# A change to a kernel

A Trainium2 kernel in raw Bass. Each change is traced through the code before it is run; then its result is given, and at the end why.

## The inputs

From the reference program:

~~~python
D_MODEL = 1024
BATCH = 1
SEQ = 1024
DEPTH = 1
DEC_BATCH = 1
DEC_SEQ = 256
PAST_LEN = 128
HEAD_DIM = 64
N_Q_HEADS = 16
N_KV_HEADS = 4
GQA_GROUP = N_Q_HEADS // N_KV_HEADS
ATTN_WIDTH = N_Q_HEADS * HEAD_DIM
KV_WIDTH = N_KV_HEADS * HEAD_DIM
WINDOW = 128
BLOCK = 128
ROPE_THETA = 10000.0
SSM_HEADS = 8
SSM_HEAD_DIM = 64
SSM_INNER = SSM_HEADS * SSM_HEAD_DIM
SSM_GROUPS = 2
SSM_STATE = 128
SSM_CONV = 5
SSM_CHUNK = 128
XBC_WIDTH = SSM_INNER + 2 * SSM_GROUPS * SSM_STATE
DT_WIDTH = 2 * SSM_HEADS
N_MEM = 256
MEM_HEADS = 4
MEM_HEAD_DIM = 128
MEM_WIDTH = MEM_HEADS * MEM_HEAD_DIM
MIX_WIDTH = ATTN_WIDTH + SSM_INNER + MEM_WIDTH
IN_WIDTH = ATTN_WIDTH + 2 * KV_WIDTH + SSM_INNER + XBC_WIDTH + DT_WIDTH + MEM_WIDTH
D_FF = 2816
FFN_CONV = 3
EPS = 1e-6
kernel_name = "hymba_window_ssd_memory_encoder"
~~~

The reference program's inputs, by name, type and shape:

~~~text
x_prompt: float32 [1, 1024, 1024]
x_sample: float32 [1, 256, 1024]
mem_prompt: float32 [1, 256, 1024]
mem_sample: float32 [1, 256, 1024]
norm1_w: float32 [1, 1024]
w_in: float32 [1, 1024, 3600]
q_norm_w: float32 [1, 64]
k_norm_w: float32 [1, 64]
attn_sink: float32 [1, 16]
ssm_conv_w: float32 [1, 5, 1024]
ssm_conv_b: float32 [1, 1024]
ssm_dt_bias: float32 [1, 2, 8]
ssm_A_log: float32 [1, 2, 8]
ssm_D: float32 [1, 8]
ssm_norm_w: float32 [1, 512]
mem_norm_w: float32 [1, 1024]
w_mem_kv: float32 [1, 1024, 1024]
mq_norm_w: float32 [1, 128]
mk_norm_w: float32 [1, 128]
w_out: float32 [1, 2048, 1024]
norm2_w: float32 [1, 1024]
w_ffn_up: float32 [1, 1024, 5632]
ffn_conv_w: float32 [1, 3, 5632]
ffn_conv_b: float32 [1, 5632]
w_ffn_down: float32 [1, 2816, 1024]
~~~

## The kernel

This version passes the check below. Parts that the changes do not touch are left out, as marked.

~~~python
import concourse.bass as bass
from concourse import mybir
from contextlib import ExitStack
import numpy as np
FP32 = mybir.dt.float32
F32R = mybir.dt.float32r
ALU = mybir.AluOpType
ACT = mybir.ActivationFunctionType
AX = mybir.AxisListType
P = 128
D = 1024
KC = D // P
SEQ, DEC = 1024, 256
TP, TS = SEQ // P, DEC // P
NT = TP + TS
TOK = NT * P
NMT = 4
HQ, HKV, DH = 16, 4, 64
# ... lines 19 to 22 left out
NF = F // P
EPS = 1e-6
PW = 512
# ... lines 26 to 33 left out
class Bufs:
# ... lines 35 to 37 left out
    def sb(self, name, shape, dt=FP32):
        return self.ctx.enter_context(self.nc.sbuf_tensor(name, shape, dt))
    def ps(self, name, shape):
        return self.ctx.enter_context(self.nc.psum_tensor(name, shape, FP32))
    def sem(self, name):
        self.own.append(self.held.enter_context(self.nc.semaphore(name)))
        return self.own[-1]
    def sems(self, name, n):
        return [self.sem(f"{name}{i}") for i in range(n)]
# ... lines 47 to 81 left out
def norm_transpose(nc, tag, parts, ident_dram, src):
    tiles = sum(count for _, count, _, _ in parts)
    with ExitStack() as ctx:
        b = Bufs(nc, ctx)
        ident = b.sb(f"{tag}_ident", [P, P])
# ... lines 87 to 89 left out
        junk = b.sb(f"{tag}_junk", [P, 2, D])
# ... lines 91 to 153 left out
        def _(dve):
# ... lines 155 to 160 left out
            def low(t, s, hi, lo, t0):
                dve.wait_ge(hi_done, t + 1)
                cols = ds((t - t0) * P, P)
# ... lines 164 to 197 left out
def projections(nc, hi, lo, memory_tokens, w_in, w_mem, proj, k_twice, mem_proj, xbc_c, acs_rows, small, ident_dram, tri_dram,
                rope_dram, conv_dram, R):
    PIECES, RAW, BANKS = 4, 2, 7
# ... lines 201 to 208 left out
    with ExitStack() as ctx:
        b = Bufs(nc, ctx)
        raw = b.sb("pj_raw", [P, RAW, rows, PW])
# ... lines 212 to 217 left out
        ident = b.sb("pj_ident", [H2, H2])
# ... lines 219 to 230 left out
        w_hi_done, w_split = b.sem("pj_whid"), b.sem("pj_split")
# ... lines 232 to 234 left out
        taps_loaded, zeroed, tapped = b.sem("cv_const"), b.sem("cv_zero"), b.sem("cv_tap")
# ... lines 236 to 634 left out
        def _(act):
# ... lines 636 to 706 left out
            def turned_back(i):
# ... lines 708 to 716 left out
                a.activation(b_tok, b_ps, ACT.Copy).then_inc(S["b"], 1)
# ... lines 718 to 753 left out
        self.ident = b.sb("at_ident", [P, P])
# ... lines 755 to 773 left out
        self.ident = far("me_ident", [P, P])
# ... lines 775 to 786 left out
def attention(nc, proj, early, mem_proj, mem_early, ident_dram, mix_t):
    WIN = 3 * P
    with ExitStack() as ctx:
        b = Bufs(nc, ctx)
        ident, mask, k_two, v_sb, sinkb, q_raw = early.ident, early.mask, early.k_two, early.v, early.sink, early.q_raw
# ... lines 792 to 811 left out
        q_loaded, memory_loaded = b.sems("at_ql", 2), b.sem("me_early")
# ... lines 813 to 838 left out
        def _(pool):
            b.clear_previous(pool)
            g = nc.gpsimd
            def queries(t, s):
                pool.wait_ge(S["qhi"], t + 1)
                g.tensor_tensor(q_two[:, :, 1].bitcast(F32R), q_raw[:, s], q_two[:, :, 0],
                                ALU.subtract).then_inc(S["qlo"], 1)
# ... lines 846 to 854 left out
        def high(act, t, s):
# ... lines 856 to 859 left out
            nc.scalar.activation(q_two[:, :, 0].bitcast(F32R), q_raw[:, s], ACT.Copy).then_inc(S["qhi"], 1)
        def q_evac(act, s, c, n):
            act.wait_ge(S["x"], n)
            nc.scalar.activation(qt[:, s, 4 * c:4 * c + 4], x_ps[:, c % 2], ACT.Copy).then_inc(S["xcopy"], 1)
        @block.scalar
        def _(act):
# ... lines 866 to 872 left out
            def tile(t, s):
# ... lines 874 to 877 left out
                for h in range(HQ):
# ... lines 879 to 882 left out
                    nc.scalar.activation(pr[:, h % 4, 0:w], sm[:, h, 0:w], ACT.Exp, bias=nm[:, s, h:h + 1],
                                         scale=-1.0, accum_out=rowsum[:, s, h:h + 1]).then_inc(S["e"], 1)
# ... lines 885 to 890 left out
            def output_evac(t, c, u):
# ... lines 892 to 894 left out
                nc.scalar.activation(ot[:, 4 * c * P:4 * (c + 1) * P], x_ps[:, c], ACT.Copy).then_inc(S["xcopy"], 1)
                if c == 1:
                    act.wait_ge(S["xcopy"], u)
                    dst = mix_t[t] if isinstance(t, int) else mix_t[ds(t, 1)]
                    act.dma_start(dst[..., 0:KC * P], ot[:, :]).then_inc(stored, 16)
# ... lines 900 to 904 left out
        def _(dve):
# ... lines 906 to 908 left out
            for t in range(NT):
                cols = slice(t * P, (t + 1) * P)
                dve.wait_ge(S["khi"], t + 1)
                v.tensor_tensor(kt_lo[:, :, cols], key_bank(t), kt_hi[:, :, cols].bitcast(FP32),
                                ALU.subtract).then_inc(S["klo"], 1)
# ... lines 914 to 928 left out
            def tile(t, s):
# ... lines 930 to 933 left out
                for h in range(HQ):
# ... lines 935 to 942 left out
                    v.tensor_tensor_reduce(out=sm[:, h, 1:1 + w], in0=s_ps[:, h % 2, 0:w],
                                           in1=mask[:, k0 * P:k0 * P + w],
                                           scale=-(DH ** -0.5), scalar=nsink[:, h:h + 1], op0=ALU.add,
# ... lines 946 to 956 left out
        def _(pe):
# ... lines 958 to 999 left out
            def tile(t, s):
# ... lines 1001 to 1005 left out
                for h in range(HQ):
# ... lines 1007 to 1009 left out
                    cols = slice(c0, c0 + w) if isinstance(c0, int) else ds(c0, w)
# ... lines 1011 to 1035 left out
def memory(nc, proj, early, mix_t, w_out, first):
# ... lines 1037 to 1040 left out
    with ExitStack() as ctx:
        b = Bufs(nc, ctx)
        ident, k_n, v_sb, q_n = early.ident, early.k_n, early.v, early.q_n
# ... lines 1044 to 1061 left out
        q_loaded = b.sems("me_ql", 2)
        w_loaded, mix_loaded = b.sems("wf_rawl", 2), b.sem("wf_mixl")
        w_hi_done, w_split = b.sem("wf_whid"), b.sem("wf_wsplit")
# ... lines 1065 to 1067 left out
        def steps(body, first=0, last=NT):
# ... lines 1069 to 1073 left out
        def _(sp):
            def load(t, s):
# ... lines 1076 to 1078 left out
                if t >= 2:
                    sp.wait_ge(w_split, t - 1)
                sp.dma_start(first.raw[:, s], w_out[t * P:(t + 1) * P, :]).then_inc(w_loaded[s], 16)
                if t in MIX_LOADS:
# ... lines 1083 to 1085 left out
                    sp.dma_start(first.mix[:, :, :], mix_t[n][:, 0:first.CHUNKS * P]).then_inc(mix_loaded, 16)
# ... lines 1087 to 1095 left out
        def _(act):
            a = nc.scalar
            for i in range(2):
                for m in range(2):
                    act.wait_ge(S["kt"], 2 * i + m + 1)
                    k = 2 * i + m
                    a.activation(kt[:, :, k * P:(k + 1) * P], (t_ps[:, 0:2] if m == 0 else t_ps[:, 2:4]
                                 ).rearrange("p a b c -> p (a b) c"), ACT.Copy).then_inc(S["kcopy"], 1)
            def q_copy(t):
# ... lines 1105 to 1107 left out
                a.activation(qt[:, :, :], q_ps[:, :, :], ACT.Copy).then_inc(S["qcopy"], 1)
# ... lines 1109 to 1126 left out
            def mix_high(n):
                act.wait_ge(mix_loaded, 16 * n + 16)
                a.activation(first.m_hi[:, n], first.mix[:, :, :], ACT.Copy).then_inc(m_hi_done, 1)
            def store(t):
# ... lines 1131 to 1133 left out
                a.activation(ot[:, :], ot_ps[:, :, :], ACT.Copy).then_inc(S["otcopy"], 1)
# ... lines 1135 to 1142 left out
        def _(dve):
# ... lines 1144 to 1149 left out
            def scale(t):
# ... lines 1151 to 1176 left out
            def weights(k):
# ... lines 1178 to 1183 left out
                v.tensor_tensor(w_lo, w, w_hi.bitcast(FP32), ALU.subtract).then_inc(w_split, 1)
            def mix_low(n):
                dve.wait_ge(m_hi_done, n + 1)
                v.tensor_tensor(first.m_lo[:, n], first.mix[:, :, :], first.m_hi[:, n].bitcast(FP32),
                                ALU.subtract).then_inc(m_split, 1)
# ... lines 1189 to 1266 left out
def ssm_forward(nc, proj, xbc_c, acs_rows, ident_dram, small, R, mix_t, k_twice, mask_dram, ahead):
    XW = NS * PS
    with ExitStack() as ctx:
        b = Bufs(nc, ctx)
        ident, wn, xc = R["turn_ident"], R["norm_w"], R["xc"]
# ... lines 1272 to 1300 left out
        loaded, z_loaded, rows_loaded = b.sems("sf_l", 2), b.sems("sf_zl", 2), b.sems("sf_rl", 2)
# ... lines 1302 to 1305 left out
        def order(engine, body, reset=None):
# ... lines 1307 to 1405 left out
        def _(pool):
# ... lines 1407 to 1411 left out
            def rstd_of(t, first=False):
                pool.wait_ge(S["sq"], t + 1)
                g.tensor_tensor(mse[:, :], ms[:, :], eps[:, :], ALU.add).then_inc(S["pow"], 1)
# ... lines 1415 to 1430 left out
        def _(act):
# ... lines 1432 to 1439 left out
            def store(t, first=False):
# ... lines 1441 to 1443 left out
                a.activation(ot[:, :], t_ps[:, :, :], ACT.Copy).then_inc(S["tcopy"], 1)
# ... lines 1445 to 1447 left out
            def body(t, s):
# ... lines 1449 to 1453 left out
                a.activation(b_tok[:, :, :], m_ps[:, 0:2], ACT.Copy).then_inc(S["bcopy"], 1)
                a.activation(x_tok[:, :, :], x_ps[:, :, :], ACT.Copy).then_inc(S["xcopy"], 1)
                act.wait_ge(S["acs"], t + 1)
                for d in range(2):
# ... lines 1458 to 1468 left out
                    a.activation(drop[:, d], drop[:, d], ACT.Exp, scale=-1.0).then_inc(S["e"], 1)
# ... lines 1470 to 1477 left out
        def _(dve):
# ... lines 1479 to 1481 left out
            def gate(t, s):
                dve.wait_ge(S["diag"], t + 1)
                dve.wait_ge(S["y"], 2 * t + 2)
                v.tensor_tensor(hp(y[:, s]), hp(y[:, s]), g_ps[:, :, :], ALU.add).then_inc(S["gated"], 1)
# ... lines 1486 to 1494 left out
            def body(t, s):
# ... lines 1496 to 1522 left out
                v.tensor_tensor(y[:, s], y[:, s], yb, ALU.add).then_inc(S["y"], 1)
# ... lines 1524 to 1527 left out
                v.tensor_tensor(state[:, :, :], scaled[:, :, :], s_ps[:, :, :], ALU.add).then_inc(S["h"], 1)
# ... lines 1529 to 1538 left out
            def reset(k):
                if k:
                    dve.wait_ge(S["h"], 2 * TP)
# ... lines 1542 to 1546 left out
class FirstWeights:
    CHUNKS = KC + 2
    REST = TOK - D
    def __init__(self, nc, ctx, h_hi, h_lo):
        b = Bufs(nc, ctx)
        self.h = (h_hi, h_lo)
        self.raw = b.sb("wo_raw", [P, 2, D])
        self.mix = b.sb("wo_mix", [P, self.CHUNKS, P])
        self.m_hi = b.sb("wo_mhi", [P, 2, self.CHUNKS, P], F32R)
        self.m_lo = b.sb("wo_mlo", [P, 2, self.CHUNKS, P], F32R)
    def columns(self, buf, k, c0, n):
        if k < KC:
            return buf[:, k, c0:c0 + n]
        row = (k - KC) * (D // self.REST) + c0 // self.REST
# ... lines 1561 to 1567 stand in the diff
        b = Bufs(nc, ctx)
        w1_hi = b.sb("wo_hi", [P, CHUNKS[1], D], F32R)
        w1_lo = b.sb("wo_lo", [P, CHUNKS[1], D], F32R)
        ident = b.sb("wo_ident", [P, P])
        wt = b.sb("wo_wt", [P, KC])
        xn = b.sb("wo_xn", [P, D])
        ms = b.sb("wo_ms", [P, NT])
        mse = b.sb("wo_mse", [P, NT])
        rstd = b.sb("wo_rstd", [P, NT])
        half_ = b.sb("wo_half", [P, 1])
# ... lines 1578 to 1583 stand in the diff
        const_loaded = b.sem("wo_const")
        w_hi_done, w_split = b.sem("wo_whid"), b.sem("wo_wsplit")
        m_hi_done, m_split = b.sem("wo_mhid"), b.sem("wo_msplit")
        multiplied, added = b.sem("wo_mm"), b.sem("wo_added")
# ... lines 1588 to 1594 stand in the diff
                return x1_prompt[:, ds(t, 1), :]
            return x1_prompt[:, t:t + 1, :] if t < TP else x1_sample[:, t - TP:t - TP + 1, :]
        def turned_tile(t):
            return x1_tile(t).rearrange("p o (k n) -> p (o k) n", n=P)
# ... lines 1599 to 1608 stand in the diff
        def tile_of(buf, t):
            return buf[:, t:t + 1] if isinstance(t, int) else buf[:, ds(t, 1)]
        @block.sync
        def _(sp):
            def chunk(k, s):
                if k >= CHUNKS[0] + 2:
                    sp.wait_ge(w_split, k - CHUNKS[0] - 1)
                rows = slice(k * P, (k + 1) * P)
                sp.dma_start(raw[:, s], w_out[rows, :]).then_inc(w_loaded[s], 16)
            x_v = x_dram.rearrange("(t p) d -> p t d", p=P)
            sp.dma_start(x1_prompt[:, 0:2, :], x_v[:, 0:2, :]).then_inc(x_loaded[0], 16)
            sp.dma_start(x1_prompt[:, 2:TP, :], x_v[:, 2:TP, :]).then_inc(x_loaded[1], 16)
            sp.dma_start(x1_sample[:, :, :], x_v[:, TP:NT, :]).then_inc(x_loaded[1], 16)
            sp.dma_start(ident[:, :], ident_dram).then_inc(const_loaded, 16)
# ... lines 1623 to 1634 stand in the diff
            nc.gpsimd.memset(half_[:, :], -0.5).then_inc(half_set, 1)
            nc.gpsimd.memset(eps[:, :], EPS).then_inc(half_set, 1)
            pool.wait_ge(half_set, 2)
            with pool.Fori(0, NT) as t:
                pool.wait_ge(squared, t + 1)
                nc.gpsimd.tensor_tensor(mse[:, ds(t, 1)], ms[:, ds(t, 1)], eps[:, :],
                                        ALU.add).then_inc(mse_done, 1)
# ... lines 1642 to 1645 left out
        def _(act):
            def high(n, s, count):
                act.wait_ge(mix_loaded, 16 * (n - 2) + 16)
                act.wait_ge(multiplied, n - 1)
                nc.scalar.activation(m_hi[:, s, 0:count], mix[:, 0:count], ACT.Copy).then_inc(m_hi_done, 1)
            def following(n, part, t, s):
                if not (isinstance(n, int) and n == 2):
                    act.wait_ge(m_split, n - 2)
                first, count = (0, CHUNKS[0]) if part == 0 else CHUNKS
                src = mix_t[t] if isinstance(t, int) else mix_t[ds(t, 1)]
                act.dma_start(mix[:, 0:count], src[..., first * P:(first + count) * P]).then_inc(mix_loaded, 16)
# ... lines 1657 to 1671 stand in the diff
            def step(u, s):
                if not (isinstance(u, int) and u == NT - 1):
                    following(NT + u + 1, 1, u + 1, 1 - s)
                if not (isinstance(u, int) and u < 1):
# ... lines 1676 to 1684 stand in the diff
            v = nc.vector
            def split(n, s, w_hi, w_lo):
                w = raw[:, s]
# ... lines 1688 to 1690 left out
                v.tensor_tensor(w_lo, w, w_hi.bitcast(FP32), ALU.subtract).then_inc(w_split, 1)
# ... lines 1692 to 1694 left out
            def low(n, s, part):
                count = CHUNKS[part]
                dve.wait_ge(m_hi_done, n - 1)
                v.tensor_tensor(m_lo[:, s, 0:count], mix[:, 0:count], m_hi[:, s, 0:count].bitcast(FP32),
                                ALU.subtract).then_inc(m_split, 1)
            def add(n, t, s):
                dve.wait_ge(multiplied, n + 1)
                x = x1_tile(t)
                v.tensor_tensor(x, x, bank[:, s], ALU.add).then_inc(added, 1)
            def norm(t):
                dve.wait_ge(rstd_done, t + 1)
# ... lines 1706 to 1716 stand in the diff
            dve.wait_ge(x_loaded[0], 16)
            for s in range(2):
                add(s, s, s)
# ... lines 1720 to 1722 left out
            with dve.Fori(1, CHUNKS[1] // 2) as j:
                for s in range(2):
                    add(2 * j + s, 2 * j + s, s)
                    low(2 * j + s + 2, s, 0)
                    weights_1(2 * j + s, s)
            for t in range(CHUNKS[1], NT):
                add(t, t, t % 2)
                low(t + 2, t % 2, int(t + 2 >= NT))
            dve.wait_ge(added, NT)
            dve.wait_ge(const_loaded, 32)
# ... lines 1733 to 1746 stand in the diff
            def operands(part, s, k, c):
                hi, lo = first.weights(k, c * PW, PW) if part == 0 else \
                    (w1_hi[:, k, c * PW:(c + 1) * PW], w1_lo[:, k, c * PW:(c + 1) * PW])
                return ((m_hi[:, s, k], hi), (m_hi[:, s, k], lo), (m_lo[:, s, k], hi))
            def tile(part, n, s):
# ... lines 1752 to 1754 left out
                last = CHUNKS[part] - 1
                for c in range(2):
                    for k in range(CHUNKS[part]):
                        for i, (l, r) in enumerate(operands(part, s, k, c)):
# ... lines 1759 to 1761 left out
            def turn(t):
# ... lines 1763 to 1765 left out
                for k in range(KC):
                    m = nc.tensor.transpose(xt[:, k], xn[:, k * P:(k + 1) * P], ident[:, :])
# ... lines 1768 to 1770 left out
            pe.wait_ge(w_split, CHUNKS[1])
            pe.wait_ge(const_loaded, 32)
            def step(u, s):
                if not (isinstance(u, int) and u < 2):
                    turn(u - 2)
                tile(1, NT + u, s)
            second_part(pe, step)
            turn(NT - 2)
            turn(NT - 1)
def ffn_up(nc, hi, lo, turned, w_up, conv_w, conv_b, act_t):
    GAP = SEQ + 1
    PAD = TOK + 3
    HALF = KC // 2
    TA, TB, TSM = slice(0, PW), slice(PW, 2 * PW), slice(SEQ, TOK)
    MID = slice(1, GAP + 1 + DEC)
    A_COLS, B_COLS, S_COLS = slice(1, 1 + PW), slice(1 + PW, 1 + 2 * PW), slice(GAP + 1, GAP + 1 + DEC)
# ... lines 1787 to 1794 stand in the diff
        t_lo = b.sb("ff_tlo", [P, KC, 2, P], F32R)
        taps = b.sb("ff_taps", [P, 2 * NF, 3])
        bias = b.sb("ff_bias", [P, 2 * NF])
        pad_g = b.sb("ff_padg", [P, PAD])
        pad_u = b.sb("ff_padu", [P, PAD])
        gate = b.sb("ff_gate", [P, PAD])
        p1_sb = b.sb("ff_p1", [P, PW])
        u2_sb = b.sb("ff_u2", [P, PW])
        u3_sb = p1_sb
# ... lines 1804 to 1813 stand in the diff
        zeroed, conv_g, conv_u = b.sem("ff_zeroed"), b.sem("ff_convg"), b.sem("ff_convu")
        gated, acted, stored = b.sem("ff_gated"), b.sem("ff_acted"), b.sem("ff_stored")
        block = b.block()
        w_v = w_up.rearrange("(k p) (g n) -> p k g n", p=P, g=2)
        S_SLOT = {"S1": (slice(4, 8), 4), "S2": (slice(0, 4), 0), "S3": (slice(4, 8), 0), "S4": (slice(0, 4), 4)}
        def sum_slot(name):
            tiles, k = S_SLOT[name]
            return turned[:, tiles, k * P:(k + HALF) * P]
        def sum_lo(name):
            tiles, k = S_SLOT[name]
            return s_lo[:, tiles, k:k + HALF, :].rearrange("p t k n -> p t (k n)")
        def sum_hi(name):
            return {"S1": hi[:, 0:HALF, TB], "S2": lo[:, 0:HALF, TB], "S3": s_hi[:, 0], "S4": s_hi[:, 1]}[name]
        def sum_hi_tiles(name):
            return sum_hi(name).rearrange("p k (t n) -> p t k n", n=P)
        def tokens_of(name, part, k):
# ... lines 1830 to 1834 left out
            k0, cols = {"A11": (0, TA), "A12": (HALF, TA), "A22": (HALF, TB)}[name]
            return (hi, lo)[part][:, k0 + k, cols]
        def weights_of(name, part, i, k):
            if name[0] == "T":
                k0, g = {"T1": (0, 0), "T3": (0, 1), "T4": (HALF, 0), "T2": (HALF, 1)}[name]
                return (t_hi, t_lo)[part][:, k0 + k, g]
            k0, g = {"B11": (0, 0), "B21": (HALF, 0), "B22": (HALF, 1)}[name]
            return (b_hi, b_lo)[part][:, i % 2, k0 + k, g]
# ... lines 1843 to 1850 stand in the diff
                sp.wait_ge(t_split, i)
                for g in range(2):
                    sp.dma_start(raw[:, :, g], w_v[:, :, g, i * P:(i + 1) * P]).then_inc(raw_loaded, 16)
            def store(i):
                sp.wait_ge(acted, i + 1)
                sp.dma_start(act_t[i], gate[:, MID]).then_inc(stored, 16)
# ... lines 1857 to 1860 left out
                store(i)
            sp.wait_ge(stored, 16 * NF)
# ... lines 1863 to 1873 stand in the diff
                if i >= 2:
                    act.wait_ge(product["P3"], i - 1)
                    act.wait_ge(product["SU"], i - 1)
                a.activation(b_hi[:, i % 2], raw[:, :, :, :], ACT.Copy).then_inc(b_hi_done, 1)
            def weight_sums_high(i):
                act.wait_ge(t_summed, 4 * i + 4)
                if i >= 1:
# ... lines 1881 to 1888 stand in the diff
                act.wait_ge(product["P1"], i + 1)
                if i >= 1:
                    act.wait_ge(block_done["UB"], i)
                    act.wait_ge(block_done["GB"], i)
                a.activation(p1_sb[:, :], x_ps[:, :], ACT.Copy).then_inc(copied["P1"], 1)
            def copy_u2(i):
# ... lines 1895 to 1897 left out
                a.activation(u2_sb[:, :], x_ps[:, :], ACT.Copy).then_inc(copied["U2"], 1)
            def copy_u3(i):
                act.wait_ge(product["P7"], i + 1)
                act.wait_ge(block_done["GA"], i + 1)
                a.activation(u3_sb[:, :], x_ps[:, :], ACT.Copy).then_inc(copied["U3"], 1)
            def copy_sample_gate(i):
# ... lines 1904 to 1906 left out
                a.activation(pad_g[:, S_COLS], v_ps[:, 0:DEC], ACT.Copy).then_inc(copied["SG"], 1)
            def copy_sample_up(i):
                act.wait_ge(product["SU"], i + 1)
                if i >= 1:
                    act.wait_ge(conv_u, 3 * i)
                a.activation(pad_u[:, S_COLS], v_ps[:, DEC:2 * DEC], ACT.Copy).then_inc(copied["SU"], 1)
# ... lines 1913 to 1928 stand in the diff
            weight_sums_high(1)
            silu(0)
            for i in range(1, NF):
# ... lines 1932 to 1940 left out
                copy_sample_up(i)
        @block.vector
        def _(dve):
            v = nc.vector
            def first_weights_low(g):
                dve.wait_ge(b_hi_done, g + 1)
                v.tensor_tensor(b_lo[:, 0, :, g], raw[:, :, g], b_hi[:, 0, :, g].bitcast(FP32), ALU.subtract
                                ).then_inc(b_split, 1)
            def weights_low(i):
                dve.wait_ge(b_hi_done, i + 2)
                v.tensor_tensor(b_lo[:, i % 2], raw[:, :, :, :], b_hi[:, i % 2].bitcast(FP32), ALU.subtract
                                ).then_inc(b_split, 1)
            def weight_sums(i):
                w11, w12, w21, w22 = raw[:, 0:HALF, 0], raw[:, 0:HALF, 1], raw[:, HALF:KC, 0], raw[:, HALF:KC, 1]
                dve.wait_ge(b_split, i + 2)
                v.tensor_tensor(w11, w12, w11, ALU.subtract).then_inc(t_summed, 1)
                v.tensor_tensor(w12, w22, w12, ALU.subtract).then_inc(t_summed, 1)
                dve.wait_ge(t_summed, 4 * i + 1)
                v.tensor_tensor(w22, w22, w11, ALU.subtract).then_inc(t_summed, 1)
                dve.wait_ge(t_summed, 4 * i + 3)
                v.tensor_tensor(w21, w21, w22, ALU.subtract).then_inc(t_summed, 1)
            def weight_sums_low(i):
# ... lines 1963 to 1977 stand in the diff
            def gate_a(i):
                dve.wait_ge(product["P2"], i + 1)
                dve.wait_ge(copied["P1"], i + 1)
                v.tensor_tensor(pad_g[:, A_COLS], p1_sb[:, :], y_ps[:, :], ALU.add).then_inc(block_done["GA"], 1)
            def gate_b(i):
                dve.wait_ge(product["P4"], i + 1)
                dve.wait_ge(copied["U3"], i + 1)
                v.tensor_tensor(pad_g[:, B_COLS], u3_sb[:, :], w_ps[:, :], ALU.add).then_inc(block_done["GB"], 1)
            def up_b(i):
                dve.wait_ge(product["P5"], i + 1)
                dve.wait_ge(copied["U3"], i + 1)
                v.tensor_tensor(pad_u[:, B_COLS], u3_sb[:, :], z_ps[:, :], ALU.add).then_inc(block_done["UB"], 1)
            def up_a(i):
                dve.wait_ge(product["P3"], i + 1)
                dve.wait_ge(copied["U2"], i + 1)
                v.tensor_tensor(pad_u[:, A_COLS], u2_sb[:, :], z_ps[:, :], ALU.add).then_inc(block_done["UA"], 1)
            def conv(i, k, c, src, dst, done):
# ... lines 1995 to 1999 left out
                cols = (None, slice(0, GAP + DEC), slice(2, GAP + 2 + DEC))[k]
# ... lines 2001 to 2010 left out
            def conv_up(i, k):
# ... lines 2012 to 2015 left out
                conv(i, k, NF + i, pad_u, up[:, MID], conv_u)
# ... lines 2017 to 2020 left out
            def finish(i):
                up_a(i)
# ... lines 2023 to 2040 stand in the diff
            weights_low(1)
            weight_sums(1)
# ... lines 2043 to 2060 left out
        def _(pe):
# ... lines 2062 to 2084 left out
            def p6(i):
                pe.wait_ge(t_split, i + 1)
                pe.wait_ge(copied["P1"], i + 1)
                if i == 0:
                    pe.wait_ge(s_split, 1)
                multiply("P6", x_ps[:, :], i, "T2", "S2", False)
            def p7(i):
                pe.wait_ge(copied["U2"], i + 1)
                if i == 0:
                    pe.wait_ge(s_split, 2)
# ... lines 2095 to 2100 left out
            def p5(i):
                if i >= 1:
                    pe.wait_ge(block_done["UA"], i)
                if i == 0:
                    pe.wait_ge(s_split, 3)
                multiply("P5", z_ps[:, :], i, "T1", "S1", True)
            def p3(i):
                pe.wait_ge(block_done["UB"], i + 1)
                if i == 0:
                    pe.wait_ge(s_split, 4)
# ... lines 2111 to 2139 left out
def ffn_down(nc, act_t, w_down, x1_dram, out):
    HF = NF // 2
    RAWS, RING = 4, 3
    TA, TB, TSM = slice(0, PW), slice(PW, 2 * PW), slice(SEQ + 1, SEQ + 1 + DEC)
    ORDER = (("P1", HF), ("S", NF), ("P5", HF), ("P6", HF), ("P2", HF), ("P7", HF), ("P3", HF), ("P4", HF))
    with ExitStack() as ctx:
# ... lines 2146 to 2148 left out
        raw = b.sb("fd_raw", [P, RAWS, 2, PW])
# ... lines 2150 to 2157 left out
        loaded = b.sems("fd_l", RAWS)
        x1_loaded = b.sems("fd_x1l", 2)
# ... lines 2160 to 2170 left out
        def loads(n):
# ... lines 2172 to 2179 left out
            if name == "S":
                cols = slice(PW, D) if k < HF else slice(0, D)
# ... lines 2182 to 2216 left out
        def out_block(name):
            rows, cols = {"P2": (0, 0), "P3": (0, 1), "P4": (1, 0), "P7": (1, 1)}[name]
# ... lines 2219 to 2231 left out
        def _(sp):
# ... lines 2233 to 2237 left out
            def load_x1(name):
# ... lines 2239 to 2243 left out
                sp.dma_start(as_sample(dst) if name == "S" else dst, block_of(x1_dram, name)).then_inc(done, 16)
# ... lines 2245 to 2281 left out
        def _(act):
            a = nc.scalar
            def high(n):
# ... lines 2285 to 2289 left out
                for dst, src in zip(split_places(c_hi, n), operands(n)):
                    a.activation(dst, src, ACT.Copy).then_inc(hi_done, 1)
            def keep_p5():
                for t in range(4):
                    act.wait_ge(product["P5"], t + 1)
                    a.activation(p5[:, t], y_ps[:, t], ACT.Copy).then_inc(taken["P5"], 1)
# ... lines 2296 to 2300 left out
        def _(dve):
            v = nc.vector
            def add(n):
# ... lines 2304 to 2313 left out
            def take(name):
# ... lines 2315 to 2326 left out
                for t in range(4):
# ... lines 2328 to 2332 left out
                    v.tensor_tensor(dst, src, bank[:, t], ALU.add).then_inc(taken[name], 1)
            def residual(buf, name, done, after):
# ... lines 2335 to 2337 left out
                for t in range(4):
                    v.tensor_tensor(buf[:, t], buf[:, t], block_[:, t], ALU.add).then_inc(done, 1)
# ... lines 2340 to 2354 left out
        def _(pe):
# ... lines 2356 to 2358 left out
            def step(n):
# ... lines 2360 to 2364 left out
                for t in range(4):
                    if first and FREED_BY[name] is not None:
                        pe.wait_ge(taken[FREED_BY[name]], t + 1)
                    if name == "S":
                        rows, cols = slice((t // 2) * P, (t // 2 + 1) * P), slice(PW * (1 + t % 2), PW * (2 + t % 2))
                    else:
                        rows, cols = slice(t * P, (t + 1) * P), slice(PW, 2 * PW)
# ... lines 2372 to 2381 left out
def encoder(nc, tokens, w_in, w_mem, w_out, w_up, w_down, norm_w, norm2_t, small, ident, masks, rope, tri,
            conv_w, conv_b, ssm_conv, out, scratch):
    proj, mem_proj, xbc_c, mix_t = scratch
    k_twice = nc.dram_tensor("scratch_k_twice", (TOK, 2 * HKV * DH), FP32, kind="Internal").ap()
    acs_rows = nc.dram_tensor("scratch_acs_rows", (NT, 2 * NS * P), FP32, kind="Internal").ap()
    with ExitStack() as ctx:
        b = Bufs(nc, ctx)
        R = {k: b.sb(f"ss_{k}", [P, NT, 2 * NS]) for k in ("dt", "acs", "e_acs", "e_tot", "dec", "a")}
        R["tri"] = b.sb("ss_tri", [P, 2, P])
        with FarEnd(nc, [("mem_hi", [P, KC, NMT * P], F32R), ("mem_lo", [P, KC, NMT * P], F32R)]) as memory_tokens:
            with nc.sbuf_tensor("act_hi", [P, KC, TOK], F32R) as hi, \
                    nc.sbuf_tensor("act_lo", [P, KC, TOK], F32R) as lo:
# ... lines 2394 to 2401 left out
        attention(nc, proj, ahead, mem_proj, mem_early, ident, mix_t)
    x1_dram = nc.dram_tensor("scratch_x1", (TOK, D), FP32, kind="Internal").ap()
    act_t = nc.dram_tensor("scratch_act", (NF, P, TOK + 1), FP32, kind="Internal").ap()
    with nc.sbuf_tensor("h_hi", [P, KC, TOK], F32R) as hi, nc.sbuf_tensor("h_lo", [P, KC, TOK], F32R) as lo:
        with ExitStack() as ctx:
            first = FirstWeights(nc, ctx, hi, lo)
            memory(nc, proj, mem_early, mix_t, w_out, first)
            mem_held.close()
            held = ExitStack()
# ... lines 2411 to 2417 stand in the diff
    ffn_down(nc, act_t, w_down, x1_dram, out)
    Bufs.clear_last(nc)
def window_masks():
    q, k = np.arange(P)[:, None], np.arange(3 * P)[None] - P
    band = np.abs(k - q) <= 128
    return np.array([np.where(band & (t * P + k >= 0) & (t * P + k < n * P), 0, NEG)
                     for n in (TP, TS) for t in range(n)], np.float32)
def rope_tables():
# ... lines 2426 to 2429 left out
    return tab.reshape(2, TP, P, DH).transpose(2, 0, 1, 3).astype(np.float32)
# ... lines 2431 to 2433 left out
def kernel(**inputs):
# ... lines 2435 to 2459 left out
    scratch = [nc.dram_tensor(f"scratch_{n}", s, FP32, kind="Internal").ap() for n, s in (
# ... lines 2461 to 2467 left out
~~~

## The check

Each version is built for the chip and then run in the instruction-level simulator with its race detector on. The run must end, and the outputs must be finite and agree with the reference within bounds. A version can fail by a data race, a semaphore race, a deadlock, NaN or inf, wrong values, a read of memory that it has not written, or a refusal by the build. The simulator fills memory that was never written with NaN and refuses most reads of bytes that still belong to an earlier tile.

## Change 1, to the kernel above

~~~diff
--- before.py
+++ after.py
@@ -1561,7 +1561,7 @@
         return buf[:, row:row + n // self.REST, D:TOK]
     def weights(self, k, c0=0, n=D):
         return [self.columns(buf, k, c0, n) for buf in self.h]
-def out_projection(nc, w_out, first, mix_t, x_dram, x1_prompt, x1_sample, x1_dram, norm_wt, ident_dram, h_hi, h_lo):
+def out_projection(nc, w_out, first, mix_t, x_dram, x1_prompt, x1_sample, x1_dram, norm_wt, w_up, ident_dram, h_hi, h_lo):
     CHUNKS = (KC + 2, KC - 2)
     raw, mix, m_hi, m_lo = first.raw, first.mix, first.m_hi, first.m_lo
     with ExitStack() as ctx:
@@ -1578,6 +1578,7 @@
         eps = b.sb("wo_eps", [P, 1])
         bank = b.ps("wo_bank", [P, 2, 2, PW])
         xt = b.ps("wo_xt", [P, KC, P])
+        junk = b.ps("wo_junk", [P, D])
         x_loaded = b.sems("wo_xl", 2)
         w_loaded = b.sems("wo_rawl", 2)
         mix_loaded = b.sem("wo_mixl")
@@ -1588,7 +1589,8 @@
         half_set, squared, mse_done, rstd_done = (b.sem(f"wo_{n}") for n in ("hs", "sq", "mses", "rs"))
         normed, transposed, scaled = b.sem("wo_xns"), b.sem("wo_tr"), b.sem("wo_scaled")
         h_hi_done, h_lo_done = b.sem("wo_hhi"), b.sem("wo_hlo")
-        x1_stored = b.sem("wo_x1st")
+        x1_stored, up_loaded = b.sem("wo_x1st"), b.sem("wo_up")
+        s_summed, s_high = b.sem("wo_ssum"), b.sem("wo_shigh")
         block = b.block()
         def x1_tile(t):
             if not isinstance(t, int):
@@ -1599,10 +1601,10 @@
         def second_part(engine, body):
             for u in range(2):
                 body(u, u)
-            with engine.Fori(1, NT // 2 - 1) as j:
+            with engine.Fori(1, 3) as j:
                 for s in range(2):
                     body(2 * j + s, s)
-            for u in (NT - 2, NT - 1):
+            for u in range(6, NT):
                 body(u, u % 2)
         def cols(t):
             return slice(t * P, (t + 1) * P) if isinstance(t, int) else ds(t * P, P)
@@ -1623,12 +1625,18 @@
             sp.dma_start(wt[:, :], norm_wt).then_inc(const_loaded, 16)
             for k in range(CHUNKS[0], 2 * KC):
                 chunk(k, k % 2)
+            sp.wait_ge(w_split, CHUNKS[1])
+            first_up = raw.rearrange("p s (a g n) -> p (s a) g n", g=2, n=P)
+            w_v = w_up.rearrange("(k p) (g n) -> p k g n", p=P, g=2)
+            for g in range(2):
+                sp.dma_start(first_up[:, :, g], w_v[:, :, g, 0:P]).then_inc(up_loaded, 16)
             for t in range(NT):
                 sp.wait_ge(added, NT + t + 1)
                 if t > 0:
                     sp.wait_ge(x1_stored, 16 * t)
                 sp.dma_start(x1_dram[t * P:(t + 1) * P, :], x1_tile(t)).then_inc(x1_stored, 16)
             sp.wait_ge(x1_stored, 16 * NT)
+            sp.wait_ge(up_loaded, 32)
         @block.gpsimd
         def _(pool):
             b.clear_previous(pool)
@@ -1657,15 +1665,18 @@
                 high(n, s, count)
             def square(t):
                 act.wait_ge(added, NT + t + 1)
-                if isinstance(t, int) and t == 0:
-                    act.wait_ge(w_split, CHUNKS[1])
-                else:
+                if not (isinstance(t, int) and t == 0):
                     act.wait_ge(squared, t)
-                nc.scalar.activation(raw[:, 0], x1_tile(t), ACT.Square, scale=D ** -0.5,
+                nc.scalar.activation(junk[:, :].unsqueeze(1), x1_tile(t), ACT.Square, scale=D ** -0.5,
                                      accum_out=ms[:, ds(t, 1)]).then_inc(squared, 1)
             def norm_high(t):
                 act.wait_ge(scaled, t + 1)
                 nc.scalar.activation(h_hi[:, :, cols(t)], turned_tile(t), ACT.Copy).then_inc(h_hi_done, 1)
+            def sums_high(t):
+                act.wait_ge(s_summed, 4 * t + 4)
+                for place, tile, k in ((h_hi, t + TP // 2, KC // 2), (h_lo, t, 0)):
+                    nc.scalar.activation(place[:, 0:KC // 2, cols(t + TP // 2)], turned_tile(tile)[:, k:k + KC // 2],
+                                         ACT.Copy).then_inc(s_high, 1)
             for n in range(2, NT):
                 following(n, 0, n, n % 2)
             following(NT, 1, 0, 0)
@@ -1676,9 +1687,12 @@
                     square(u - 1)
                 if not (isinstance(u, int) and u < 2):
                     norm_high(u - 2)
+                if isinstance(u, int) and u >= 7:
+                    sums_high(u - 7)
             second_part(act, step)
             square(NT - 1)
             norm_high(NT - 2)
+            sums_high(TP // 2 - 1)
             norm_high(NT - 1)
         @block.vector
         def _(dve):
@@ -1706,11 +1720,23 @@
                 if not (isinstance(t, int) and t == 0):
                     dve.wait_ge(transposed, t)
                 v.tensor_scalar(xn[:, :], x1_tile(t), rstd[:, ds(t, 1)], None, ALU.mult).then_inc(normed, 1)
-            def turned(t):
+            def token_sum(t, n):
+                first, second = (turned_tile(t + i) for i in (0, TP // 2))
+                a11, a12, a21, a22 = (a[:, k:k + KC // 2] for a in (first, second) for k in (0, KC // 2))
+                out, x, y, op = ((a22, a21, a22, ALU.add), (a21, a11, a21, ALU.subtract),
+                                 (a11, a22, a11, ALU.subtract), (a12, a12, a11, ALU.subtract))[n]
+                if n == 0:
+                    dve.wait_ge(h_lo_done, t + TP // 2 + 1)
+                if n >= 2:
+                    dve.wait_ge(s_summed, 4 * t + n - 1 + (n == 3))
+                v.tensor_tensor(out, x, y, op).then_inc(s_summed, 1)
+            def turned(t, between=None):
                 dve.wait_ge(transposed, t + 1)
                 dve.wait_ge(x1_stored, 16 * t + 16)
                 v.tensor_tensor(turned_tile(t), xt[:, :, :],
                                 bc(wt[:, :].unsqueeze(2), [P, KC, P]), ALU.mult).then_inc(scaled, 1)
+                if between is not None:
+                    between()
                 dve.wait_ge(h_hi_done, t + 1)
                 v.tensor_tensor(h_lo[:, :, cols(t)], turned_tile(t),
                                 h_hi[:, :, cols(t)].bitcast(FP32), ALU.subtract).then_inc(h_lo_done, 1)
@@ -1733,14 +1759,25 @@
             def step(u, s):
                 if not (isinstance(u, int) and u in (0, NT - 1)):
                     low(NT + u + 1, 1 - s, 1)
+                summing = isinstance(u, int) and u >= 7
+                def rest_of_sums():
+                    for n in (2, 3):
+                        token_sum(u - 7, n)
+                if summing:
+                    for n in range(2):
+                        token_sum(u - 7, n)
                 if not (isinstance(u, int) and u < 1):
                     norm(u - 1)
                 if not (isinstance(u, int) and u < 2):
-                    turned(u - 2)
+                    turned(u - 2, rest_of_sums if summing else None)
+                if isinstance(u, int) and u == NT - 1:
+                    for n in range(2):
+                        token_sum(TP // 2 - 1, n)
                 add(NT + u, u, s)
             second_part(dve, step)
-            turned(NT - 2)
+            turned(NT - 2, lambda: token_sum(TP // 2 - 1, 2))
             norm(NT - 1)
+            token_sum(TP // 2 - 1, 3)
             turned(NT - 1)
         @block.tensor
         def _(pe):
@@ -1787,8 +1824,8 @@
     with ExitStack() as ctx:
         b = Bufs(nc, ctx)
         s_lo = ctx.enter_context(nc.sbuf_tensor("ff_slo", [P, TP, KC, P], F32R, side="right"))
+        raw = b.sb("ff_raw", [P, KC, 2, P])
         s_hi = b.sb("ff_shi", [P, 2, HALF, PW], F32R)
-        raw = b.sb("ff_raw", [P, KC, 2, P])
         b_hi = b.sb("ff_bhi", [P, 2, KC, 2, P], F32R)
         b_lo = b.sb("ff_blo", [P, 2, KC, 2, P], F32R)
         t_hi = b.sb("ff_thi", [P, KC, 2, P], F32R)
@@ -1804,10 +1841,9 @@
         up = b.ps("ff_up", [P, 3 * PW])
         x_ps, y_ps, w_ps, z_ps, v_ps = (b.ps(f"ff_{n}ps", [P, PW]) for n in "xywzv")
         const_loaded, raw_loaded = b.sem("ff_const"), b.sem("ff_rawl")
-        first_loaded = b.sems("ff_fl", 2)
         b_hi_done, b_split = b.sem("ff_bhid"), b.sem("ff_bsplit")
         t_summed, t_hi_done, t_split = b.sem("ff_tsum"), b.sem("ff_thid"), b.sem("ff_tsplit")
-        s_summed, s_hi_done, s_split = b.sem("ff_ssum"), b.sem("ff_shid"), b.sem("ff_ssplit")
+        s_hi_done, s_split = b.sem("ff_shid"), b.sem("ff_ssplit")
         product = {n: b.sem(f"ff_{n}") for n in ("P1", "P2", "P3", "P4", "P5", "P6", "P7", "SG", "SU")}
         copied = {n: b.sem(f"ff_c{n}") for n in ("P1", "U2", "U3", "SG", "SU")}
         block_done = {n: b.sem(f"ff_d{n}") for n in ("GA", "GB", "UA", "UB")}
@@ -1843,8 +1879,6 @@
         TERMS = ((0, 0), (0, 1), (1, 0))
         @block.sync
         def _(sp):
-            for g in range(2):
-                sp.dma_start(raw[:, :, g], w_v[:, :, g, 0:P]).then_inc(first_loaded[g], 16)
             sp.dma_start(taps[:, :, :], conv_w).then_inc(const_loaded, 16)
             sp.dma_start(bias[:, :], conv_b).then_inc(const_loaded, 16)
             def load(i):
@@ -1863,11 +1897,13 @@
         @block.gpsimd
         def _(pool):
             b.clear_previous(pool)
+            for pad in (pad_g, pad_u):
+                for c in (0, GAP, PAD - 1):
+                    nc.gpsimd.memset(pad[:, c:c + 1], 0.0).then_inc(zeroed, 1)
         @block.scalar
         def _(act):
             a = nc.scalar
             def first_weights_high(g):
-                act.wait_ge(first_loaded[g], 16)
                 a.activation(b_hi[:, 0, :, g], raw[:, :, g], ACT.Copy).then_inc(b_hi_done, 1)
             def weights_high(i):
                 act.wait_ge(raw_loaded, 32 * i)
@@ -1881,8 +1917,7 @@
                     act.wait_ge(product["P5"], i)
                     act.wait_ge(product["P4"], i)
                 a.activation(t_hi[:, :, :, :], raw[:, :, :, :], ACT.Copy).then_inc(t_hi_done, 1)
-            def token_sums_high(n, name):
-                act.wait_ge(s_summed, 4)
+            def token_sums_high(name):
                 a.activation(sum_hi_tiles(name), sum_slot(name).rearrange("p t (k n) -> p t k n", n=P), ACT.Copy
                              ).then_inc(s_hi_done, 1)
             def copy_p1(i):
@@ -1913,16 +1948,15 @@
             def silu(i):
                 act.wait_ge(conv_g, 3 * i + 3)
                 a.activation(gate[:, MID], gate[:, MID], ACT.Silu).then_inc(gated, 1)
-            act.wait_ge(zeroed, 2)
             for g in range(2):
                 first_weights_high(g)
+            act.wait_ge(zeroed, 6)
             copy_p1(0)
             weight_sums_high(0)
             copy_sample_gate(0)
-            for n, name in enumerate(("S2", "S3", "S1", "S4")):
-                token_sums_high(n, name)
-                if n == 0:
-                    copy_sample_up(0)
+            for name in ("S3", "S4"):
+                token_sums_high(name)
+            copy_sample_up(0)
             copy_u2(0)
             copy_u3(0)
             weights_high(1)
@@ -1963,15 +1997,9 @@
                 dve.wait_ge(t_hi_done, i + 1)
                 v.tensor_tensor(t_lo[:, :, :, :], raw[:, :, :, :], t_hi[:, :, :, :].bitcast(FP32), ALU.subtract
                                 ).then_inc(t_split, 1)
-            def token_sum(n):
-                a11, a12, a21, a22 = (sum_slot(x) for x in ("S2", "S4", "S3", "S1"))
-                out, x, y, op = ((a22, a21, a22, ALU.add), (a21, a11, a21, ALU.subtract),
-                                 (a11, a22, a11, ALU.subtract), (a12, a12, a11, ALU.subtract))[n]
-                if n >= 2:
-                    dve.wait_ge(s_summed, {2: 1, 3: 3}[n])
-                v.tensor_tensor(out, x, y, op).then_inc(s_summed, 1)
-            def token_sum_low(n, name):
-                dve.wait_ge(s_hi_done, n + 1)
+            def token_sum_low(name):
+                if name in ("S3", "S4"):
+                    dve.wait_ge(s_hi_done, 1 if name == "S3" else 2)
                 v.tensor_tensor(sum_lo(name).rearrange("p t (k n) -> p t k n", n=P),
                                 sum_slot(name).rearrange("p t (k n) -> p t k n", n=P),
                                 sum_hi_tiles(name).bitcast(FP32), ALU.subtract).then_inc(s_split, 1)
@@ -2023,18 +2051,15 @@
                 for k in range(3):
                     conv_up(i, k)
                 multiply(i)
-            v.memset(pad_g[:, :], 0.0).then_inc(zeroed, 1)
-            v.memset(pad_u[:, :], 0.0).then_inc(zeroed, 1)
             for g in range(2):
                 first_weights_low(g)
             weight_sums(0)
-            token_sum(0)
+            token_sum_low("S2")
             weight_sums_low(0)
-            for n in range(1, 4):
-                token_sum(n)
+            token_sum_low("S3")
+            token_sum_low("S1")
             gate_a(0)
-            for n, name in enumerate(("S2", "S3", "S1", "S4")):
-                token_sum_low(n, name)
+            token_sum_low("S4")
             dve.wait_ge(const_loaded, 32)
             gate_b(0)
             up_b(0)
@@ -2411,7 +2436,7 @@
             x1_prompt, x1_sample = (held.enter_context(nc.sbuf_tensor(n, [P, tiles, D], FP32, side="right"))
                                     for n, tiles in (("x1_prompt", TP), ("x1_sample", TS)))
             out_projection(nc, w_out, first, mix_t, tokens[0:TOK, :], x1_prompt, x1_sample, x1_dram, norm2_t,
-                           ident, hi, lo)
+                           w_up, ident, hi, lo)
         turned = x1_prompt[:, :, :]
         held.close()
         ffn_up(nc, hi, lo, turned, w_up, conv_w, conv_b, act_t)
~~~

### Trace

1. Hunks in order.
- `out_projection` takes `w_up`.
- New PSUM `junk` [P, D].
- New semaphores `up_loaded`, `s_summed`, `s_high`.
- `second_part` loops `Fori(1, 3)` and unrolls u = 6..9.
- SP loads the first `w_up` block into `raw`, viewed as [P, 8, 2, 128].
- `square` writes `junk` instead of `raw[:, 0]`; new `sums_high`.
- New DVE `token_sum`; `turned` gains `between`; the steps call them.
- `ffn_up`: `ff_raw` is allocated before `ff_shi`; `first_loaded` and its loads and waits go.
- Pool memsets six pad columns in place of the full DVE memsets.
- Token sums leave `ffn_up`; S2 and S1 high parts leave too; ACT and DVE orders change.
- The call passes `w_up`.

2. PSUM space. `wo_bank` is 2*2*512*4 = 8 KiB, `wo_xt` 4 KiB and `wo_junk` 4 KiB: 16 KiB, exactly eight banks. Each size is a whole number of 2 KiB banks, and `FirstWeights` allocates no PSUM. An fp32 ScalarE write to PSUM is legal under the Trainium skill's PSUM page. `junk[:, :].unsqueeze(1)` is [P, 1, 1024], the shape of `x1_tile(t)`. Nobody else touches those banks, and successive writes are separated by `act.wait_ge(squared, t)`. Closed.

3. Loop split. u = 0, 1 unrolled, then j = 1, 2 gives 2..5, then 6..9: ten steps on ACT, DVE and PE, with parity kept by `u % 2`. u = 7, 8, 9 are now Python integers, as `u >= 7` needs, and `x1_tile` picks the sample buffer at 8 and 9.

4. Can the `w_up` DMA overwrite `raw` while a weight chunk is still read? The chunks are k = 10..15, six in all. SP waits `w_split, CHUNKS[1]` = 6. Each `w_split` increment sits on the DVE subtraction that reads `raw` and `w_hi`, so the high part is finished as well. `square` no longer writes `raw`. The two DMAs fill g = 0 and g = 1; `sp.wait_ge(up_loaded, 32)` demands both full counts, as the Trainium skill's DMA page requires. `w_split` reaches 6 in the first part, which does not depend on the x1 stores behind this wait. No hang.

5. Token-sum order on DVE.
- u = 7: sums (0,0), (0,1); `norm(6)`; `turned(5)` with (0,2), (0,3) in between.
- u = 8: (1,0), (1,1); `norm(7)`; `turned(6)` with the rest.
- u = 9: (2,0), (2,1); `norm(8)`; `turned(7)` with the rest; then (3,0), (3,1); `add`.
- After: `turned(8)` with (3,2); `norm(9)`; (3,3); `turned(9)`.
Sixteen increments, in order of t and n.

6. Are the inputs ready? (t,0) waits `h_lo_done` t+5: values 5, 6, 7, 8 from `turned(4)` up to `turned(7)`, each earlier in DVE order. That low part waited for the high copy, which waited for `scaled`, so both tiles are turned and their ACT readers are finished. The x1 stores are finished too, through `x1_stored` inside `turned`. (t,2) reads the new a22 and waits 4t+1. (t,3) reads the new a11 and waits 4t+2+1 = 4t+3. (t,1) overwrites a21, an input of (t,0), in place and with no wait between, as the removed `token_sum` did, and reads nothing that (t,0) wrote. The formulas match the removed ones under S2 = a11, S4 = a12, S3 = a21, S1 = a22.

7. Does `sums_high` destroy something live? It waits 4t+4. It writes S1 (tile t+4, k 4..7) into `h_hi[:, 0:4, cols(t+4)]` and S2 (tile t, k 0..3) into `h_lo[:, 0:4, cols(t+4)]`. These equal `hi[:, 0:HALF, TB]` and `lo[:, 0:HALF, TB]` of `sum_hi`. The ordinary high and low parts there were finished before (t,0). Of the unsummed tokens, `tokens_of` names A11, A12 and A22, never the first half of TB. The first-part weights in `h_hi`/`h_lo` are dead once tiles are turned, since the matmuls that used them precede the second part. Closed.

8. Could ACT and DVE deadlock? At u = 7 ACT runs `square(6)`, `norm_high(5)`, `sums_high(0)`. DVE needs `rstd_done` 7 (from `square(6)`), sets `scaled` 6, completes sum 4, then waits `h_hi_done` 6 from `norm_high(5)`, ahead of `sums_high(0)`. At the end ACT runs `square(9)`, `norm_high(8)`, `sums_high(3)`, `norm_high(9)`. From ACT, DVE needs for (3,3) `h_hi_done` 9 and, behind `rstd_done` 10, `square(9)`, both earlier on ACT than `sums_high(3)`. Then `turned(9)` waits `h_hi_done` 10, after `sums_high(3)` has what it needs. No cycle.

9. Who writes `ff_raw` before `first_weights_high`? No instruction under that name. `wo_raw` is the first allocation of `FirstWeights` after `h_hi` and `h_lo`; `ff_raw` is now the first left allocation of `ffn_up` after the same two, with `s_lo` on the right. Both are 8 KiB. Byte layout: (s a) = 2*4 = 8, g = 2, n = 128, equal to [KC, 2, P]. `w_v` is sliced alike. The bytes are therefore right if allocation is a plain stack, and the DMA is awaited inside the earlier block. Would the simulator refuse bytes written under the old name? The passing kernel already reads `turned` after `held.close()` with `s_lo` over the same 32 KiB, so stale handles work there. That is the old name reading its own data, though, so it does not settle the reverse case. The memory write is real and completed; a small doubt remains.

10. Pads. PAD = 1283; A is 1..512, B 513..1024, GAP 1025, samples 1026..1281. The memsets cover 0, 1025 and 1282, so every column has a writer. DVE reads pads only after `gate_a(0)`, which waits `copied["P1"]`; ACT issued that copy after `zeroed` 6. All six increments are Pool's, and the wait takes them all.

11. `ffn_up` order. DVE low parts go S2, S3, S1, S4, matching `s_split` 1, 2, 3, 4 in p6, p7, p5, p3. S3 and S4 wait `s_hi_done` 1 and 2, matching ACT. S3 low now precedes `gate_a(0)`: does ACT's S3 high depend on that gate? It stands behind `copy_p1(0)`, `weight_sums_high(0)` and `copy_sample_gate(0)`. Previously S2 high stood behind the sample gate too and p6 needed it, so the PE must issue the sample gate product before p6. The printed user of GA is `copy_u3`, later. SU earlier stood before S3 high, which p7 needed, so SU is before p7; its later copy adds no cycle. Part of the PE order is left out.

12. In-place safety: S1 and S2 slots are read only by their DVE low parts now; S3 and S4 highs finish before their lows. The later `load(1)` waits `t_split` 1, after the last reading of the first raw block.

13. Weighing. Counts, aliasing and orders close. The riskiest access is the read of `ff_raw` without a write under its name, supported by the moved allocation and by `sp.wait_ge(up_loaded, 32)`. A refusal there would be the first failure; the forecast is a pass.

Verdict before the run: it passes the check (chance of passing: 79 in 100).

### Result

The version read memory that it had not written, or went out of bounds.

~~~text
RuntimeError: Attempt to read data for sbuf tensor ff_raw (id: 120) accessed memory that's potentially conflicting with
  - wo_raw (line 39, 
~~~

## Trying a fix

Step 9 located the fault but called it a small doubt: `ff_raw` (id 120) has no write of its own before `first_weights_high`; its bytes still belong to `wo_raw`, allocated through line 39, and the removed loads were that write. The message is cut. One tensor must span both stages instead.

~~~diff
--- before.py
+++ after.py
@@ -1551,5 +1551,4 @@
         b = Bufs(nc, ctx)
         self.h = (h_hi, h_lo)
-        self.raw = b.sb("wo_raw", [P, 2, D])
         self.mix = b.sb("wo_mix", [P, self.CHUNKS, P])
         self.m_hi = b.sb("wo_mhi", [P, 2, self.CHUNKS, P], F32R)
@@ -1815,5 +1814,5 @@
             turn(NT - 2)
             turn(NT - 1)
-def ffn_up(nc, hi, lo, turned, w_up, conv_w, conv_b, act_t):
+def ffn_up(nc, raw, hi, lo, turned, w_up, conv_w, conv_b, act_t):
     GAP = SEQ + 1
     PAD = TOK + 3
@@ -1825,5 +1824,5 @@
         b = Bufs(nc, ctx)
         s_lo = ctx.enter_context(nc.sbuf_tensor("ff_slo", [P, TP, KC, P], F32R, side="right"))
-        raw = b.sb("ff_raw", [P, KC, 2, P])
+        raw = raw.rearrange("p s (a g n) -> p (s a) g n", g=2, n=P)
         s_hi = b.sb("ff_shi", [P, 2, HALF, PW], F32R)
         b_hi = b.sb("ff_bhi", [P, 2, KC, 2, P], F32R)
@@ -2428,7 +2427,9 @@
     x1_dram = nc.dram_tensor("scratch_x1", (TOK, D), FP32, kind="Internal").ap()
     act_t = nc.dram_tensor("scratch_act", (NF, P, TOK + 1), FP32, kind="Internal").ap()
-    with nc.sbuf_tensor("h_hi", [P, KC, TOK], F32R) as hi, nc.sbuf_tensor("h_lo", [P, KC, TOK], F32R) as lo:
+    with nc.sbuf_tensor("h_hi", [P, KC, TOK], F32R) as hi, nc.sbuf_tensor("h_lo", [P, KC, TOK], F32R) as lo, \
+            nc.sbuf_tensor("wo_raw", [P, 2, D], FP32) as raw:
         with ExitStack() as ctx:
             first = FirstWeights(nc, ctx, hi, lo)
+            first.raw = raw
             memory(nc, proj, mem_early, mix_t, w_out, first)
             mem_held.close()
@@ -2440,5 +2441,5 @@
         turned = x1_prompt[:, :, :]
         held.close()
-        ffn_up(nc, hi, lo, turned, w_up, conv_w, conv_b, act_t)
+        ffn_up(nc, raw, hi, lo, turned, w_up, conv_w, conv_b, act_t)
     ffn_down(nc, act_t, w_down, x1_dram, out)
     Bufs.clear_last(nc)
~~~

`wo_raw` now lives beside `h_hi` and `h_lo`, so the prefetched block is written and read under one live tensor. It occupies the same 8 KiB place, and `ff_raw` disappears, so neither stage needs more space. The view matches the one the DMA fills. Remaining risks are a left-out use of `raw` that needs a tensor handle, and a later fault in the reordered token sums or pads, hidden until now. Both look small. Chance of passing: 87 in 100.

The patched version passed the check.

The pass confirms that giving `wo_raw` a lifetime over both stages cures the refusal; it was not run on a chip. The prefetch stays and no wait is added. By the try's own account the block keeps its place and its view, so the same loads and reads meet the same bytes as in change 1: the patch changes which allocation owns them, which quiets the check, and mends nothing shown to go wrong on a chip. "One tensor must span both stages" is too strong: the passing kernel reads `turned` after `held.close()`, so the writing name would likely serve. `turned` still outlives its allocation. The pass does not test the token-sum or pad hunks alone.

## Why change 1 failed

The rule comes from the check: most reads through a name are refused while its bytes still belong to an earlier tile, even at the same address. Before the change, `first_loaded` and the two loads into `raw` at the head of `ffn_up` protected these reads: block 0 was written and read under one name.

On a chip only addresses count. The view has the layout of `[P, KC, 2, P]`, both names begin after the same two left tensors, and `sp.wait_ge(up_loaded, 32)` awaits the full counts that the DMA page requires. Harm is therefore unlikely if the bases coincide; not run.

The trace in hindsight. Step 9 went wrong in its weighing. It asked the right question, and then let "The memory write is real and completed" outweigh the stated rule that most reads of bytes belonging to an earlier tile are refused. The decisive fact was in hand and was left as "a small doubt".

The printed code gave the contrast: `turned = x1_prompt[:, :, :]` is passed on, so those bytes are read under the name that wrote them even after `held.close()`. Step 13 repeated the error by offering the moved allocation as support, although equal addresses do not transfer ownership. The patched version keeps one tensor allocated over both stages, so that it needs neither the matching order of allocations nor a second name.

Step 9's layout arithmetic holds: 2 * 4 = 8 chunks and 8 KiB. The token-sum thresholds in steps 6 to 8 also recount correctly, and the patched version showed no second fault.

To carry over. When a change prefetches data into one allocation and reads it through a new allocation at the same address, check that the first read uses the tensor that was written; this simulator tracks the owner as well as the bytes.
